# A change to a kernel

A Trainium2 kernel in Tile. Each change is traced through the code before it is run; then its result is given, and at the end why.

## The inputs

From the reference program:

~~~python
D_MODEL = 1024
BATCH = 1
SEQ = 256
DEPTH = 2
N_HEADS = 16
HEAD_DIM = 64
ATTN_DIM = N_HEADS * HEAD_DIM
ROT_DIM = HEAD_DIM // 4
ROPE_THETA = 500000.0
D_FF = 2816
FFN_RESIDUAL_WEIGHT = 0.5
N_A_LAYERS = DEPTH // 2
N_B_LAYERS = DEPTH - N_A_LAYERS
DILATION_PAIRS = ((128, 1), (512, 4), (2048, 16))
MOBA_BLOCK = 256
MOBA_TOPK = 3
MOBA_Q_CHUNK = 32
RMS_EPS = 1e-6
kernel_name = 'hybrid_dilated_moba_yoco'
_drawn_inputs = setup_inputs
def setup_inputs(seed: int = 0) -> dict:
    key = jax.random.key(seed)
    ks = jax.random.split(key, 18)
    f32 = jnp.float32
    def w(k, shape, fan_in):
        return jax.random.normal(k, shape, f32) * (fan_in ** -0.5)
    def gain(k, shape):
        return 1.0 + 0.02 * jax.random.normal(k, shape, f32)
    return {
        'x': jax.random.normal(ks[0], (BATCH, SEQ, D_MODEL), f32),
        'ffn1_norm': gain(ks[1], (DEPTH, D_MODEL)),
        'ffn1_w_gate': w(ks[2], (DEPTH, D_MODEL, D_FF), D_MODEL),
        'ffn1_w_up': w(ks[3], (DEPTH, D_MODEL, D_FF), D_MODEL),
        'ffn1_w_down': w(ks[4], (DEPTH, D_FF, D_MODEL), D_FF),
        'mix_norm': gain(ks[5], (DEPTH, D_MODEL)),
        'ffn2_norm': gain(ks[6], (DEPTH, D_MODEL)),
        'ffn2_w_gate': w(ks[7], (DEPTH, D_MODEL, D_FF), D_MODEL),
        'ffn2_w_up': w(ks[8], (DEPTH, D_MODEL, D_FF), D_MODEL),
        'ffn2_w_down': w(ks[9], (DEPTH, D_FF, D_MODEL), D_FF),
        'a_w_qkv': w(ks[10], (N_A_LAYERS, D_MODEL, 3 * ATTN_DIM), D_MODEL),
        'a_w_o': w(ks[11], (N_A_LAYERS, ATTN_DIM, D_MODEL), ATTN_DIM),
        'kv_norm': gain(ks[12], (D_MODEL,)),
        'kv_w': w(ks[13], (D_MODEL, 2 * ATTN_DIM), D_MODEL),
        'b_w_q': w(ks[14], (N_B_LAYERS, D_MODEL, ATTN_DIM), D_MODEL),
        'b_w_o': w(ks[15], (N_B_LAYERS, ATTN_DIM, D_MODEL), ATTN_DIM),
        'final_norm': gain(ks[16], (D_MODEL,)),
    }
def setup_inputs(seed=0):
    import zlib
    import numpy as np
    out = dict(_drawn_inputs(seed))
    spreads = {}
    factors = {'ffn1_norm': 4.464,
     'mix_norm': 6.527,
     'ffn2_norm': 5.076,
     'kv_norm': 8.0,
     'final_norm': 2.859}
    for name, (base, spread) in spreads.items():
        noise = np.random.default_rng([zlib.crc32(name.encode()), seed]).standard_normal(out[name].shape)
        drawn = base * np.exp(spread * noise) if base else spread * noise
        out[name] = __import__('jax').numpy.asarray(drawn.astype(out[name].dtype))
    for name, factor in factors.items():
        out[name] = (out[name] * factor).astype(out[name].dtype)
    return out
~~~

## The kernel

This version passes the check below.

~~~python
from contextlib import ExitStack
import numpy as np
import concourse.bass as bass
import concourse.tile as tile
from concourse import mybir
from concourse.masks import make_identity
from concourse._compat import with_exitstack
F32 = mybir.dt.float32
F32R = mybir.dt.float32r
AF = mybir.ActivationFunctionType
ALU = mybir.AluOpType
P = 128
S = 256
NT = S // P
D = 1024
KD = D // P
F = 2816
KF = F // P
H = 16
DH = 64
HG = 4
NG = H // HG
ROT = 16
HALF = ROT // 2
LEAD = 4
SEVEN = {f: {i: i + 1 for i in range(8)} for f in ("f20", "f21")}
SEVEN["f10"] = {0: 1, 1: 2, 2: 4, 4: 6, 5: 8, 7: 9}
SEVEN["f11"] = {0: 1, 1: 2, 3: 4, 4: 5, 5: 8, 6: 9, 7: 10}
EARLY = {"f10": {8 + 2 * i: 1 + i for i in range(4)}, "f20": {12: 6, 16: 7}, "f11": {6 + 2 * i: 1 + i for i in range(6)}, "f21": {12: 6, 16: 7}}
SPARE = {f: "x" if f == "f11" else "kx" for f in SEVEN}
EPS = 1e-6
SCALE = DH ** -0.5
BIG = 1e30
GAINS = [("ffn1_norm", 0), ("mix_norm", 0), ("ffn2_norm", 0), ("kv_norm", None),
         ("ffn1_norm", 1), ("mix_norm", 1), ("ffn2_norm", 1)]
def shape_constants():
    inv = np.float32(500000.0) ** (-np.arange(HALF, dtype=np.float32) / np.float32(HALF))
    ang = np.arange(S, dtype=np.float32)[:, None] * inv.astype(np.float32)[None, :]
    cos, sin = np.cos(ang).astype(np.float32), np.sin(ang).astype(np.float32)
    rot = np.zeros((NT, P, 2, ROT), np.float32)
    for t in range(NT):
        c, s = cos[t * P:(t + 1) * P], sin[t * P:(t + 1) * P]
        rot[t, :, 0] = np.concatenate([c, c], axis=1)
        rot[t, :, 1] = np.concatenate([-s, s], axis=1)
    diff = np.arange(S)[:, None] - np.arange(S)[None, :]
    causal = diff >= 0
    count = np.zeros((S, S), np.float32)
    for window, dil in ((128, 1), (512, 4), (2048, 16)):
        count += causal & (diff <= window) & (diff % dil == 0)
    masks = np.zeros((2, P, 3 * P), np.float32)
    for i, c in enumerate((count, causal.astype(np.float32))):
        with np.errstate(divide="ignore"):
            m = np.where(c > 0, np.log(np.maximum(c, 1)) / SCALE, -BIG).astype(np.float32)
        masks[i, :, :P] = m[:P, :P]
        masks[i, :, P:] = m[P:]
    return rot, masks
@with_exitstack
def trunk(ctx: ExitStack, tc: tile.TileContext, a: dict, out: bass.AP):
    nc = tc.nc
    PS = bass.MemoryType.PSUM
    const = ctx.enter_context(tc.tile_pool(name="const", bufs=1))
    rawp = ctx.enter_context(tc.tile_pool(name="rawp", bufs=4))
    wp = ctx.enter_context(tc.tile_pool(name="wp", bufs=8))
    xp = ctx.enter_context(tc.tile_pool(name="xp", bufs=1))
    ap_ = ctx.enter_context(tc.tile_pool(name="ap", bufs=22))
    ep = ctx.enter_context(tc.tile_pool(name="ep", bufs=5))
    pp = ctx.enter_context(tc.tile_pool(name="pp", bufs=2))
    sp = ctx.enter_context(tc.tile_pool(name="sp", bufs=4))
    accp = ctx.enter_context(tc.tile_pool(name="accp", bufs=5, space=PS))
    trp = ctx.enter_context(tc.tile_pool(name="trp", bufs=3, space=PS))
    dram = ctx.enter_context(tc.tile_pool(name="dram", bufs=1, space=bass.MemoryType.DRAM))
    def atile(shape, dt=F32, name="a"):
        return ap_.tile(shape, dt, tag="a", name=name)
    def acc(name):
        return accp.tile([P, 512], F32, tag="acc", name=name)
    def flat(ap):
        return ap.rearrange("p c n -> p (c n)")
    def parts_of(hi, lo, src, scale=1.0, later=None):
        def rest():
            if isinstance(scale, float):
                return nc.vector.tensor_sub(lo, src, hi.bitcast(F32))
            return nc.vector.scalar_tensor_tensor(lo, src, scale, hi.bitcast(F32), op0=ALU.mult, op1=ALU.subtract)
        first = nc.scalar.activation(hi, src, AF.Copy, scale=scale)
        (later or (lambda call: call()))(rest)
        return first
    def etile(name):
        return ep.tile([P, NT, S], F32, tag="e", name=name)
    def trt(name):
        return trp.tile([P, 512], F32, tag="tr", name=name)
    h = const.tile([P, NT, D], F32, name="h")
    gT = const.tile([P, len(GAINS) * KD], F32, name="gT")
    nc.scalar.dma_start(gT, a["gains"])
    BF16 = mybir.dt.bfloat16
    fill = atile([P, 512], BF16, name="fill")
    nc.vector.memset(fill, 1.0)
    busy = trt("busy")
    for i in range(8):
        nc.tensor.matmul(busy, fill[:, :P], fill, start=True, stop=True)
    ones = const.tile([P, P], F32, name="ones")
    nc.vector.memset(ones, 1.0)
    expo = const.tile([P, 1], F32, name="expo")
    nc.vector.memset(expo, -0.5)
    def table(func, after):
        scrap = sp.tile([P, 1], F32, tag="scrap", name="scrap")
        nc.scalar.activation(scrap, after, func, scale=0.0)
    table(AF.Silu, expo)
    ident = const.tile([P, P], F32, name="ident")
    make_identity(nc, ident)
    rot = const.tile([P, NT, 2, ROT], F32, name="rot")
    masks = const.tile([P, 2, 3 * P], F32, tag="late", name="masks")
    def late_constants():
        nc.sync.dma_start(rot, a["rot"].rearrange("t p c n -> p t c n"))
        nc.sync.dma_start(masks, a["masks"].rearrange("i p n -> p i n"))
    FREE = ((None, None), (None, None))
    def behind(ins, other):
        tc.add_manual_dep(ins.ins, other.ins.name, mybir.DependencyInfo(mybir.DependencyClass.NoSync, mybir.DependencyReason.DATA))
    def unit(name, k, n, srcs, later=FREE):
        raw = rawp.tile([P, k, n], F32, tag="raw", name=f"raw_{name}")
        for dst, src in srcs:
            loaded[:] = [nc.sync.dma_start(raw if dst is None else raw[:, :, dst], src)]
        return pieces_of(name, raw, k, n, later)
    def pieces_of(name, raw, k, n, later=FREE):
        pieces = []
        for j in range(0, k, 1024 // n):
            kk = min(1024 // n, k - j)
            wh = wp.tile([P, kk, n], F32R, tag="wh", name=f"wh_{name}_{j}")
            wl = wp.tile([P, kk, n], F32R, tag="wl", name=f"wl_{name}_{j}")
            r = raw[:, j:j + kk, :]
            parts = [nc.scalar.activation(wh, r, AF.Copy), nc.vector.tensor_sub(wl, r, wh.bitcast(F32))]
            firsts[:] = firsts[-1:] + parts[:1]
            for ins, other in zip(parts, later[bool(j)]):
                if other is not None:
                    behind(ins, other)
            for i in range(kk):
                pieces.append((wh[:, i, :], wl[:, i, :]))
        return pieces
    def rows(w, k0, k, c0, n):
        return w[k0 * P:(k0 + k) * P, c0:c0 + n].rearrange("(k p) n -> p k n", p=P)
    def product(accs, xh, xl, ws, first, last):
        for ac, (wh, wl) in zip(accs, ws):
            nc.tensor.matmul(ac, xh, wh, start=first(ac) if callable(first) else first, stop=False)
        for ac, (wh, wl) in zip(accs, ws):
            nc.tensor.matmul(ac, xh, wl, start=False, stop=False)
        for ac, (wh, wl) in zip(accs, ws):
            nc.tensor.matmul(ac, xl, wh, start=False, stop=last)
    def products_t(acs, wss, xs, first, last):
        for ac, ws in zip(acs, wss):
            for i, ((wh, wl), x) in enumerate(zip(ws, xs)):
                nc.tensor.matmul(ac, wh, flat(x), start=first and i == 0, stop=False)
        for ac, ws in zip(acs, wss):
            for i, ((wh, wl), x) in enumerate(zip(ws, xs)):
                nc.tensor.matmul(ac[:, :S], wl, x[:, 0, :], start=False, stop=last and i == len(ws) - 1)
    pairs, turned, firsts, loaded, powers = {}, [], [], [], []
    def gain(k, gi, name, src, tag="x"):
        if k % 2 == 0:
            pairs[tag] = xp.tile([P, 2, 2, S], F32R, tag=f"{tag}{k // 2}", name=f"x_{name}_{k}")
        x = pairs[tag][:, k % 2]
        g = gT[:, gi * KD + k:gi * KD + k + 1]
        rest = []
        turned[:] = [parts_of(x[:, 0, :], x[:, 1, :], src, g, rest.append), rest[0]()]
        return x
    class Rows:
        def __init__(self, xs):
            self.xs = xs
        def __getitem__(self, t):
            return [tuple(x[:, i, t * P:(t + 1) * P] for i in range(2)) for x in self.xs]
    class Norm:
        def __init__(self, gi, name, also=None):
            self.gi, self.name, self.also = gi, name, also
            self.x, self.x2, self.col, self.row, self.late, self.turns = [], [], None, None, [], []
        def scale(self, k, src):
            self.x.append(gain(k, self.gi, self.name, src))
        def queue(self, ins):
            if self.turns:
                behind(ins, self.turns[-1][1])
        def finish(self):
            v = sp.tile([P, NT], F32, tag="var", name=f"v_{self.name}")
            nc.vector.scalar_tensor_tensor(v, self.sums[:, :, 0], EPS, self.sums[:, :, 1], op0=ALU.add, op1=ALU.add)
            r = sp.tile([P, NT], F32, tag="rms", name=f"c_{self.name}")
            powers[:] = [nc.gpsimd.tensor_tensor(r, v, expo.to_broadcast([P, NT]), op=ALU.pow)]
            half = sp.tile([P, NT], F32, tag="half", name=f"half_{self.name}")
            self.queue(nc.vector.tensor_scalar_mul(half, r, 0.5))
            less = sp.tile([P, NT], F32, tag="less", name=f"less_{self.name}")
            self.queue(nc.vector.tensor_scalar_mul(less, r, -0.5))
            self.less = [less[:, t:t + 1] for t in range(NT)]
            self.col = [r[:, t:t + 1] for t in range(NT)]
            self.half = [half[:, t:t + 1] for t in range(NT)]
        def spread(self, bank=trt):
            ps = bank(f"row_{self.name}")[:, :S]
            for t in range(NT):
                if not t:
                    diag = etile(f"diag_{self.name}")[:, :, :P]
                self.queue(nc.vector.tensor_scalar_mul(diag[:, t], ident, self.col[t]))
                nc.tensor.matmul(ps[:, t * P:(t + 1) * P], ones, diag[:, t], start=True, stop=True)
            self.row = sp.tile([P, S], F32, tag="row", name=f"r_{self.name}", bufs=1)
            nc.vector.tensor_copy(self.row, ps)
        def part(self, t, c):
            if not c and not t:
                self.sums = sp.tile([P, NT, 2], F32, tag="sums", name=f"sums_{self.name}")
            junk = atile([P, 512], name=f"sq_{self.name}_{t}{c}")
            nc.scalar.activation(junk, h[:, t, c * 512:(c + 1) * 512], AF.Square, scale=D ** -0.5,
                                 accum_out=self.sums[:, t, c:c + 1])
        def turn(self, c):
            trs = []
            for j in range(2):
                tr = trt(f"x_{self.name}_{c}{j}")
                for i in range(2):
                    k = 4 * c + 2 * j + i
                    for t in range(NT):
                        nc.tensor.transpose(tr[:, (2 * i + t) * P:(2 * i + t + 1) * P], h[:, t, k * P:(k + 1) * P], ident)
                    src = tr[:, i * S:(i + 1) * S]
                    self.scale(k, src)
                    if self.also is not None:
                        self.x2.append(gain(k, self.also, f"{self.name}2", src, "kx"))
                self.turns.append(list(turned))
        def last(self):
            if self.late is not None:
                self.turn(1)
                self.late = None
                self.finish()
        def done(self, t, c):
            self.part(t, c)
            if (t, c) == (0, 1):
                self.turn(0)
    class Agenda:
        def __init__(self):
            self.now, self.calls = 0.0, []
            self.hot, self.behind = (), {}
        def mark(self, ins):
            self.behind[ins.ins.engine] = ins.ins.name
            return ins
        def queue(self, ins):
            name = self.behind.get(ins.ins.engine)
            if name is not None:
                tc.add_manual_dep(ins.ins, name, mybir.DependencyInfo(mybir.DependencyClass.NoSync, mybir.DependencyReason.DATA))
        def clear(self, ahead=1.4):
            for at, call, _ in self.calls:
                if call in self.hot and at <= self.now + ahead:
                    return at - self.now + 0.01
            return 0.0
        def after(self, wait, call, *args):
            self.calls.append((self.now + wait, call, args))
            self.calls.sort(key=lambda c: c[0])
        def soon(self, call):
            self.after(0.7, call)
        def freed(self, rest):
            self.after(0.7, lambda: self.mark(rest()))
        def run_next(self):
            at, call, args = self.calls.pop(0)
            self.now = max(self.now, at)
            call(*args)
        def run(self, steps):
            for cost in steps:
                if cost is None:
                    self.run_next()
                    continue
                self.now += cost
                while self.calls and self.calls[0][0] <= self.now:
                    self.run_next()
    class Pieces:
        def __init__(self, specs, agenda):
            self.specs, self.raws, self.parts, self.rest = specs, [], [], []
            self.agenda, self.asked = agenda, 0
        def load(self, u):
            while len(self.raws) <= min(u, len(self.specs) - 1):
                name, k, n, srcs = self.specs[len(self.raws)]
                raw = rawp.tile([P, k, n], F32, tag="raw", name=f"raw_{name}")
                for dst, src in srcs:
                    ins = nc.sync.dma_start(raw if dst is None else raw[:, :, dst], src)
                if len(self.raws) > 2:
                    copy_behind(ins)
                self.raws.append(raw)
        def split(self, i):
            end = 2 * len(self.specs)
            while self.asked <= min(i, end - 1):
                m = self.asked
                self.load(m // 2 + 2)
                self.asked += 1
                self.agenda.after(self.agenda.clear(), self.emit, m)
        def emit(self, i):
            end = 2 * len(self.specs)
            while len(self.parts) <= i:
                m = len(self.parts)
                u, j = divmod(m, 2)
                self.load(u + 2)
                name, k, n, _ = self.specs[u]
                k //= 2
                raw = self.raws[u][:, j * k:j * k + k]
                wh, wl = [wp.tile([P, k, n], F32R, tag=tag, name=f"{tag}_{name}_{j}") for tag in ("wh", "wl")]
                self.agenda.queue(nc.scalar.activation(wh, raw, AF.Copy))
                self.parts.append([(wh[:, r, :], wl[:, r, :]) for r in range(k)])
                self.rest.append(lambda wl=wl, raw=raw, wh=wh: self.agenda.queue(nc.vector.tensor_sub(wl, raw, wh.bitcast(F32))))
                while len(self.rest) > (m < end - 1):
                    self.rest.pop(0)()
        def __getitem__(self, i):
            self.split(i + LEAD)
            end = 2 * len(self.specs)
            self.emit(min(i + 1, end - 1))
            return self.parts[i]
    TURNED = [(0, 0, 0, 512), (1, 0, 0, 512), (0, 1, 0, 512), (1, 1, 0, 512)]
    STRAIGHT = [(0, 0, 0, 512), (0, 1, 0, 512), (1, 0, 0, 512), (1, 1, 0, 512)]
    def split(name, src, n):
        wh, wl = [wp.tile([P, n], F32R, tag=tag, name=f"{tag}_{name}") for tag in ("wh", "wl")]
        nc.scalar.activation(wh, src, AF.Copy)
        def rest():
            nc.vector.tensor_sub(wl, src, wh.bitcast(F32))
        return [(wh[:, i:i + 512], wl[:, i:i + 512]) for i in range(0, n, 512)], rest
    def weight_sums(raw):
        both = [raw[:, i, :].rearrange("p (c n) -> p c n", n=512) for i in range(2)]
        (t1, _), (t4, t2) = [(b[:, 0], b[:, 1]) for b in both]
        nc.vector.tensor_add(both[0], raw[:, :, 512:], raw[:, 0, :].rearrange("p (c n) -> p c n", n=512))
        nc.vector.tensor_add(t2, raw[:, 1, 512:], t1)
        nc.vector.tensor_add(t4, raw[:, 1, :512], t2)
    class Scratch:
        def __init__(self, name, w, us):
            self.w, self.us = w, us
            self.q = dram.tile([4, len(us), P, 512], F32, tag=f"q_{name}", name=f"q_{name}")
        def copy(self, i, other):
            for r in range(2):
                k = 2 * self.us[i] + r
                behind(nc.sync.dma_start(self.q[2 * r:2 * r + 2, i].rearrange("c p n -> p c n"), self.w[k * P:(k + 1) * P, :].rearrange("p (c n) -> p c n", n=512)),
                       other)
        def add(self, n):
            to, by = ((0, 1), (1, 3), (3, 0), (2, 3))[n]
            to, by = [self.q[i].rearrange("i (a b) n -> (i a) (b n)", b=4) for i in (to, by)]
            return nc.gpsimd.dma_start(to, by, accum_op=ALU.add, max_dma_last_dim=2048)
        def kept(self, i):
            return lambda r: self.q[2 * r:2 * r + 2, i].rearrange("c p n -> p c n")
    ready_of, copies, adds = {}, [], {}
    def scratch(name, w, us, ats):
        x = Scratch(f"{name}_{us[0]}", w, us)
        for i in range(len(us)):
            copies.append((x, i))
            ready_of.setdefault(name, {})[len(ready_of.get(name, {}))] = x.kept(i)
        for n, at in enumerate(ats):
            adds.setdefault(at, []).append((x, n))
    def copy_behind(other):
        if copies:
            x, i = copies.pop(0)
            x.copy(i, other)
    def add_at(at, other=None):
        for x, n in adds.pop(at, ()):
            ins = x.add(n)
            if other is not None:
                behind(ins, other)
    def pair_of_rows(name, w, u, needed=False):
        raw = rawp.tile([P, 2, D], F32, tag="raw", name=f"raw_{name}_{u}")
        if needed:
            nc.sync.dma_start(raw[:, 0, :512], w[2 * u * P:(2 * u + 1) * P, :512])
            nc.sync.dma_start(raw[:, 1, :], w[(2 * u + 1) * P:(2 * u + 2) * P, :])
        else:
            nc.sync.dma_start(raw, rows(w, 2 * u, 2, 0, D))
        return raw
    def sevenths(name, w, u, kept=None, home=None):
        raw = pair_of_rows(name, w, u, kept is not None)
        (b11,), one = split(f"{name}_{u}_a", raw[:, 0, :512], 512)
        one()
        (b21, b22), two = split(f"{name}_{u}_b", raw[:, 1, :], 1024)
        two()
        if kept is None:
            weight_sums(raw)
            both = [raw[:, i, :] for i in range(2)]
        elif home is None:
            raw = rawp.tile([P, 2, D], F32, tag="raw", name=f"raw_{name}_{u}_t")
            both = [raw[:, i, :] for i in range(2)]
        else:
            both = [xp.tile([P, D], F32, tag=f"x{home + i}", name=f"t_{name}_{u}_{i}") for i in range(2)]
        if kept is not None:
            for i in range(2):
                nc.sync.dma_start(both[i].rearrange("p (c n) -> p c n", n=512), kept(i))
        (w1, w3), three = split(f"{name}_{u}_c", both[0], 1024)
        three()
        (w4, w2), four = split(f"{name}_{u}_d", both[1], 1024)
        four()
        return b11, b21, b22, w1, w3, w2, w4
    def down(name, w, blocks, sums, scale, less, segs, done, tail=4, halved=False, ready={}, inside={}):
        seven = SEVEN[name[:3]]
        order = [u for u in range(KF // 2) if u not in seven.values()]
        order = [seven[i] if i in seven else order.pop(0) for i in range(KF // 2)]
        accs = {(t, c): acc(f"dn_{name}_{t}_{c}") for t, c, _, _ in segs}
        p1, p5, p7 = [trt(f"dn_{name}_p{i}") for i in (1, 5, 7)]
        p6 = acc(f"dn_{name}_p6")
        held, begun = [], []
        def begins(ac):
            new = all(ac is not b for b in begun)
            begun.append(ac)
            return new
        def lhs(k, t):
            return [blocks[k][:, i, t * P:(t + 1) * P] for i in range(2)]
        def cols(ws, c, o=0, n=512):
            return tuple(w[:, c * 512 + o:c * 512 + o + n] for w in ws)
        def close(t, c, ac, o=0, by=scale):
            hc = h[:, t, c * 512 + o:c * 512 + o + ac.shape[1]]
            nc.vector.scalar_tensor_tensor(hc, ac, by[t], hc, op0=ALU.mult, op1=ALU.add)
        def gather():
            close(0, 0, p1)
            u, v = [atile([P, 512], name=f"u_{name}_{i}") for i in range(2)]
            nc.scalar.activation(u, p1, AF.Copy)
            nc.vector.tensor_sub(u, p6, u)
            close(0, 1, u)
            close(0, 1, p5)
            nc.vector.tensor_add(v, p7, u)
            close(1, 0, v, by=less)
            close(1, 1, v)
            close(1, 1, p5)
        for i, u in enumerate(order):
            if i in inside:
                inside[i]()
            if i in seven:
                j = list(seven).index(i)
                b11, b21, b22, w1, w3, w2, w4 = sevenths(name, w, u, ready.get(j), None if j < 2 or SPARE[name[:3]] == "x" else 2 * (j % 2))
                a11, a12, a22 = lhs(2 * u, 0), lhs(2 * u + 1, 0), lhs(2 * u + 1, 1)
                s1, s2, s3, s4 = [[sums[j][:, i, n] for i in range(2)] for n in range(4)]
                last = j == len(seven) - 1
                for ac, x, b, mine in ((p1, a11, b11, True), (accs[0, 0], a12, b21, False), (accs[0, 1], s4, b22, False),
                                       (p5, s1, w1, True), (p7, s3, w3, True), (p6, s2, w2, True), (accs[1, 0], a22, w4, False)):
                    product([ac], *x, [b], begins, last and mine)
                if last:
                    gather()
                continue
            for n, ws in enumerate(unit(f"{name}_{u}", 2, D, [(None, rows(w, 2 * u, 2, 0, D))])):
                k = 2 * i + n
                if k < KF - tail:
                    for t in range(NT):
                        ends = halved and t == 1 and k == 2 * max(set(range((KF - tail) // 2)) - set(seven)) + 1
                        for cs in ([0], [1]) if ends else ([0, 1],):
                            product([accs[t, c] for c in cs], *lhs(2 * u + n, t), [cols(ws, c) for c in cs], begins, ends and cs == [1])
                else:
                    held.append((2 * u + n, ws, k == KF - tail, k == KF - 1))
        if halved:
            close(1, 1, accs[1, 1])
        for t, c, _, _ in segs:
            split_ = halved and (t, c) == (1, 1)
            for o, n in ((0, 256), (256, 256)) if split_ else ((0, 512),):
                ac = trt(f"dn_{name}_{t}_{c}_{o}")[:, :n] if split_ else accs[t, c]
                for k, ws, head, end in held:
                    product([ac], *lhs(k, t), [cols(ws, c, o, n)], split_ and head, end)
                close(t, c, ac, o)
                done(t, c, o, n)
    def joined(s, ac):
        first = nc.scalar.activation(s, ac[:, S:], AF.Copy)
        nc.vector.tensor_add(s, ac[:, :S], s)
        return first
    def ffn_blocks(name, wg, wu, wd, norm, opening=False):
        blocks, ready = [], ready_of.get(name, {})
        seven = SEVEN[name]
        pairs = list(seven.values())
        most = 4 if SPARE[name] == "x" else 8
        def both(f, pair):
            acs = [acc(f"{name}_{n}{f}") for n in "gu"]
            cols = slice(f % 2 * P, (f % 2 + 1) * P)
            products_t(acs, [[(wh[:, cols], wl[:, cols]) for wh, wl in w] for w in pair], norm.x, True, True)
            return acs
        def join(f, gate, up):
            if f % 2 == 0:
                joins[:] = [etile(f"j_{name}_{n}{f}") for n in "gu"]
            begun = [joined(s[:, f % 2], ac) for s, ac in zip(joins, (gate, up))]
            if f % 2:
                close(f // 2, *joins)
            return begun
        def close(p, g, u):
            nc.vector.tensor_mul(g, g, norm.row.rearrange("p (o s) -> p o s", o=1).to_broadcast([P, 2, S]))
            ins = nc.scalar.activation(g, g, AF.Silu)
            if units:
                behind(ins, firsts[-2])
            nc.vector.tensor_mul(g, g, u)
            for i in range(2):
                x = atile([P, 2, S], F32R, name=f"act_{name}_{2 * p + i}")
                parts_of(x[:, 0], x[:, 1], g[:, i])
                blocks.append(x)
            gs.append(g)
            if p in pairs[:most]:
                add_up(p, g)
        def add_up(u, g):
            s = pp.tile([P, 4, P], F32, tag="pT", name=f"s_{name}_{u}")
            a11, a21, a12, a22 = [g[:, i, t * P:(t + 1) * P] for i in range(2) for t in range(NT)]
            nc.vector.tensor_sub(s[:, 0], a21, a22)
            nc.vector.tensor_sub(s[:, 1], a11, s[:, 0])
            nc.vector.tensor_sub(s[:, 2], a21, a11)
            nc.vector.tensor_sub(s[:, 3], a12, s[:, 1])
            if len(sums) < 4:
                x = ap_.tile([P, 2, 4, P], F32R, tag=f"qk{'hl'[len(sums) % 2]}", name=f"sums_{name}_{u}", bufs=2)
            else:
                x = xp.tile([P, 2, 4, P], F32R, tag=f"{SPARE[name]}{len(sums) - 4}", name=f"sums_{name}_{u}")
            parts_of(x[:, 0], x[:, 1], s)
            sums.append(x)
        done, gs, sums, fresh, joins, units = [], [], [], [], [], []
        def close_all():
            if done and norm.row is None:
                norm.spread()
            for args in done:
                join(*args)
            done.clear()
        def open_four():
            fs = range(4)
            acs = [[(trt if i > 2 or (i == 2 and n == "u") else acc)(f"{name}_{n}{i}") for n in "gu"] for i in fs]
            xT = [xp.tile([P, 2, S], F32, tag=f"kx{i}", name=f"xT_{i}") for i in range(4)]
            raws = [[rawp.tile([P, 4, 512], F32, tag="raw", name=f"raw_{n}{i}") for n in "gu"] for i in range(2)]
            steps = [(0, 1), (1, 1), (2, 2), (4, 2), (6, 2)]
            for k, kk in steps:
                for queue, dst, src in ((nc.sync, xT[k // 2][:, k % 2:k % 2 + kk], a["xT"][:, k:k + kk, :]),
                                        (nc.sync, raws[k // 4][0][:, k % 4:k % 4 + kk], rows(wg, k, kk, 0, 512)),
                                        (nc.sync, raws[k // 4][1][:, k % 4:k % 4 + kk],
                                         rows(wu, k, kk, 0, 512))):
                    queue.dma_start(dst, src)
            nc.sync.dma_start(h, a["x"].rearrange("(t p) d -> p t d", p=P))
            ws = {}
            def wide(k, i, b):
                nc.tensor.matmul(acs[i][b], ws[k][b][0][:, i * P:(i + 1) * P], flat(norm.x[k]), start=k == 0, stop=False)
            def narrow(k, i, b):
                nc.tensor.matmul(acs[i][b][:, :S], ws[k][b][1][:, i * P:(i + 1) * P], norm.x[k][:, 0, :],
                                 start=False, stop=k == KD - 1)
            for k, kk in steps:
                ks = range(k, k + kk)
                for i in ks:
                    norm.scale(i, xT[i // 2][:, i % 2, :])
                if k % 2 == 0:
                    tiles = [[wp.tile([P, 2, 512], F32R, tag=tag, name=f"{tag}_{n}0_{k}") for tag in ("wh", "wl")] for n in "gu"]
                for (wh, wl), raw in zip(tiles, raws[k // 4]):
                    part, raw = slice(k % 2, k % 2 + kk), raw[:, k % 4:k % 4 + kk]
                    nc.scalar.activation(wh[:, part], raw, AF.Copy)
                    nc.vector.tensor_sub(wl[:, part], raw, wh[:, part].bitcast(F32))
                for i in ks:
                    ws[i] = [(wh[:, i % 2], wl[:, i % 2]) for wh, wl in tiles]
                if k + kk < KD:
                    for i in ks:
                        for call in (wide, narrow):
                            for b in range(2):
                                for f in fs:
                                    call(i, f, b)
            for c in range(2):
                for t in range(NT):
                    norm.part(t, c)
            norm.late = None
            norm.finish()
            for f in fs:
                for call in (wide, narrow):
                    for i in ks:
                        for b in range(2):
                            call(i, f, b)
                if f == 1:
                    norm.spread(acc)
                    units.append([unit(f"{name}_{n}4", KD, S, [(None, rows(w, 0, KD, 4 * P, S))]) for n, w in (("g", wg), ("u", wu))])
                for ins in join(f, *acs[f]):
                    if f == 3:
                        behind(ins, firsts[-2])
        if opening:
            open_four()
        for f in range(4 if opening else 0, KF, 2):
            later = [FREE] * 2
            if f == 2 and name in ("f20", "f21"):
                later = [((None, None), (norm.turns[1][0], norm.turns[2][1])), ((None, None), norm.turns[3])]
            elif f == 2 and name == "f11":
                later = [(norm.turns[3], norm.turns[3])] * 2
            ws = zip(*(units.pop() if units else
                       [unit(f"{name}_{n}{f}", KD, S, [(None, rows(w, 0, KD, f * P, S))], turn)
                        for n, w, turn in (("g", wg, later[0]), ("u", wu, later[1]))]))
            if f == 0:
                acs = [[(trt if i and n == "u" else acc)(f"{name}_{n}{i}") for n in "gu"] for i in range(2)]
                for k, pair in enumerate(ws):
                    if k == 1:
                        norm.last()
                    for i in range(2):
                        for ac, (wh, wl) in zip(acs[i], pair):
                            cols = slice(i * P, (i + 1) * P)
                            products_t([ac], [[(wh[:, cols], wl[:, cols])]], norm.x[k:k + 1], k == 0, k == KD - 1)
                if norm.col is None:
                    norm.finish()
                done += [(i, *acs[i]) for i in range(2)]
                continue
            pair = list(zip(*ws))
            if name == "f20" and f > 2:
                copy_behind(loaded[0])
            if f == 4:
                add_at(name, powers[0])
            for raw, kept in fresh:
                nc.sync.dma_start(kept, raw)
            fresh.clear()
            if f in EARLY[name]:
                j = EARLY[name][f]
                u = pairs[j]
                raw = pair_of_rows(f"{name}_s", wd, u)
                weight_sums(raw)
                sums_ = dram.tile([P, 2, D], F32, tag=f"t_{name}_{u}", name=f"t_{name}_{u}")
                ready[j] = lambda i, x=sums_: x[:, i, :].rearrange("p (c n) -> p c n", n=512)
                fresh.append((raw, sums_))
            for i in (f, f + 1):
                acs = both(i, pair)
                close_all()
                done.append((i, *acs))
        close_all()
        inside = {1 + i + i // 2: lambda u=u: add_up(u, gs[u]) for i, u in enumerate(pairs[most:])}
        return blocks, sums, ready, inside
    def ffn(name, layer, which, norm, after, opening=False):
        wg, wu, wd = (a[f"ffn{which}_w_{n}"][layer] for n in ("gate", "up", "down"))
        blocks, sums, ready, inside = ffn_blocks(name, wg, wu, wd, norm, opening)
        if which == 1:
            table(AF.Exp, blocks[-1][:, 0, 0:1].bitcast(F32))
        down(f"{name}_d", wd, blocks, sums, norm.half, norm.less, TURNED, lambda t, c, o, n: after.done(t, c),
             ready=ready, inside=inside)
    def out_x(name, pieces, base, blocks, norm, tail=3):
        accs = [acc(f"ot_{name}_{t}{c}") for t, c, _, _ in TURNED]
        def step(i, k, ws):
            t, c, _, _ = TURNED[i]
            product([accs[i]], *[blocks[k][:, j, t * P:(t + 1) * P] for j in range(2)],
                    [tuple(w[:, c * 512:(c + 1) * 512] for w in ws)], k == 0, k == KD - 1)
        for k in range(KD - tail):
            ws = pieces[base + k][0]
            while len(blocks) <= k:
                yield None
            for i in range(4):
                step(i, k, ws)
                yield 0.68
        held = [(k, pieces[base + k][0]) for k in range(KD - tail, KD)]
        while len(blocks) < KD:
            yield None
        for i, (t, c, _, _) in enumerate(TURNED):
            for k, ws in held:
                step(i, k, ws)
            hc = h[:, t, c * 512:(c + 1) * 512]
            nc.vector.tensor_add(hc, accs[i], hc)
            norm.done(t, c)
    def rotate(v, t, name):
        n = v.shape[1]
        cs = rot[:, t, 0:1, :].to_broadcast([P, n, ROT])
        sn = rot[:, t, 1:2, :].to_broadcast([P, n, ROT])
        ta = sp.tile([P, n, ROT], F32, tag="rota", name=f"ra_{name}", bufs=2)
        tb = sp.tile([P, n, ROT], F32, tag="rotb", name=f"rb_{name}", bufs=2)
        nc.vector.tensor_mul(ta, v[:, :, :ROT], cs)
        nc.vector.tensor_mul(tb[:, :, :HALF], v[:, :, HALF:ROT], sn[:, :, :HALF])
        nc.vector.tensor_mul(tb[:, :, HALF:], v[:, :, :HALF], sn[:, :, HALF:])
        nc.vector.tensor_add(v[:, :, :ROT], ta, tb)
    def attention(agenda, operands, mask, name, blocks, late):
        segs = [slice(t * P, t * P + (t + 1) * P) for t in range(NT)]
        owns = [slice(i * DH, (i + 1) * DH) for i in range(2)]
        sms, pTs, outs, heads = {}, {}, {}, []
        def scores(p):
            g, b = divmod(p, HG // 2)
            (hi, lo), _ = operands(g)
            ps = [trt(f"s_{name}{p}_{i}") for i in range(2)]
            for t, seg in enumerate(segs):
                for n, (q, k) in enumerate(((hi, hi), (hi, lo), (lo, hi))):
                    for i, own in enumerate(owns):
                        nc.tensor.matmul(ps[i][:, seg], q[own, b, t, :],
                                         k[own, 2 + b].rearrange("p t n -> p (t n)")[:, :(t + 1) * P],
                                         start=n == 0, stop=n == 2)
            nm = sp.tile([P, 2, NT], F32, tag="nm", name=f"nm_{name}{p}")
            ls = sp.tile([P, 2, NT], F32, tag="ls", name=f"ls_{name}{p}")
            for i in range(2):
                sm = sms[p, i] = atile([P, 3 * P], name=f"sm_{name}{p}_{i}")
                for t, seg in enumerate(segs):
                    agenda.mark(nc.vector.tensor_tensor_reduce(sm[:, seg], ps[i][:, seg], mask[:, seg], scale=-SCALE, scalar=3e38,
                                                               op0=ALU.add, op1=ALU.min, accum_out=nm[:, i, t:t + 1]))
                agenda.after(0.7 + 0.7 * i + late * (p == H // 2 - 1), soften, sm, nm[:, i], ls[:, i], late and p == H // 2 - 1)
        def soften(sm, nm, ls, queue):
            for t, seg in enumerate(segs):
                ins = nc.scalar.activation(sm[:, seg], sm[:, seg], AF.Exp, bias=nm[:, t:t + 1], scale=-1.0,
                                           accum_out=ls[:, t:t + 1])
                if queue:
                    agenda.queue(ins)
            agenda.after(1.3, scale, sm, ls)
        def scale(sm, ls):
            nc.vector.reciprocal(ls, ls)
            for t, seg in enumerate(segs):
                ins = nc.gpsimd.tensor_scalar(sm[:, seg], sm[:, seg], ls[:, t:t + 1], None, op0=ALU.mult)
            heads.append(ins)
            add_at(len(heads), ins)
            if len(heads) == H:
                for at in sorted(at for at in adds if isinstance(at, int)):
                    add_at(at, ins)
        def turn(p, i):
            tr = trt(f"pt_{name}{p}_{i}")[:, :3 * P]
            for n in range(3):
                nc.tensor.transpose(tr[:, n * P:(n + 1) * P], sms[p, i][:, n * P:(n + 1) * P], ident)
            pT = pTs[p, i] = pp.tile([P, 2, 3 * P], F32R, tag="pT", name=f"pT_{name}{p}_{i}")
            agenda.mark(parts_of(pT[:, 0], pT[:, 1], tr, later=agenda.freed))
        def values(p, own_heads=range(2)):
            g, b = divmod(p, HG // 2)
            vs = operands(g)[1]
            if own_heads[0] == 0:
                outs[p] = etile(f"o_{name}{p}")[:, 0]
            s = outs[p]
            for i in own_heads:
                pT = pTs[p, i]
                po = (acc if i == own_heads[0] else trt)(f"po_{name}{p}_{i}").rearrange("p (n s) -> p n s", n=2)
                v0, v1 = [flat(v[:, 2 * b + i]) for v in vs]
                nc.tensor.matmul(po, v0, pT[:, :, :S], start=True, stop=False)
                nc.tensor.matmul(po[:, :, P:], v1, pT[:, :, S:], start=False, stop=True)
                nc.scalar.activation(s[owns[i]], po[DH:, 0], AF.Copy)
                agenda.soon(lambda i=i, po=po: close(p, i, s, po))
        def close(p, i, s, po):
            for n in range(2):
                nc.vector.tensor_add(s[owns[i]], po[:DH, n], s[owns[i]])
            if i == 1:
                x = atile([P, 2, S], F32R, name=f"oT_{name}{p}")
                agenda.after(1.4, lambda: parts_of(x[:, 0], x[:, 1], s, later=lambda rest: agenda.soon(lambda: arrived(x, rest))))
        def arrived(x, rest):
            rest()
            blocks.append(x)
            if len(blocks) == KD:
                table(AF.Silu, x[:, 0, 0:1].bitcast(F32))
        return scores, turn, values
    def mixer(name, segs, plan, wo, mask, after, late=0.0):
        n = HG * DH
        blocks, heads, qks, vss = [], {}, {}, {}
        specs = []
        for i, (norm, x, parts) in enumerate(segs):
            ends = [0]
            for part in parts:
                ends.append(ends[-1] + part[3])
            for k0 in range(0, KD, 4):
                specs.append((f"{''.join(part[0] for part in parts)}{name}{i}_{k0}", 4, ends[-1],
                              [(slice(at, at + c), rows(w, k0, 4, c0, c)) for at, (_, w, c0, c, _) in zip(ends, parts)]))
        base = 2 * len(specs)
        specs += [(f"{name}o_{u}", 2, D, [(None, rows(wo, 2 * u, 2, 0, D))]) for u in range(KD // 2)]
        agenda = Agenda()
        pieces = Pieces(specs, agenda)
        scores, turn, values = attention(agenda, lambda g: (qks[g], vss.get(g)), mask, name, blocks, late)
        def turns(p):
            for i in range(2):
                turn(p, i)
        agenda.hot = (scores, turns)
        def turn_in(g, t):
            if t == 0:
                qks[g] = [ap_.tile([P, 4, NT, P], F32R, tag=f"qk{i}", name=f"qk{i}_{name}{g}", bufs=2) for i in "hl"]
            tr = trt(f"qt_{name}{g}_{t}")
            for i, kind in enumerate("qk"):
                s = heads[kind, g, t].rearrange("p a b -> p (a b)")
                for k in range(2):
                    at = (2 * i + k) * P
                    nc.tensor.transpose(tr[:, at:at + P], s[:, k * P:(k + 1) * P], ident)
            agenda.mark(parts_of(*[x[:, :, t, :] for x in qks[g]], tr.rearrange("p (k n) -> p k n", n=P), later=agenda.freed))
            if t == NT - 1:
                for wait, step, p in plan[g]:
                    if step == "v" and p < 4:
                        for i in range(2):
                            agenda.after(wait + 1.5 * i, values, p, [i])
                    else:
                        agenda.after(wait, {"s": scores, "t": turns, "v": values}[step], p)
        def evacuate(i, t, r, ac, parts):
            at, turned = 0, []
            wide = sum(c for kind, _, _, c, _ in parts if kind != "v")
            if wide:
                rt = atile([P, wide // DH, DH], name=f"rt_{name}{i}_{t}")
                nc.scalar.activation(flat(rt), ac[:, :wide], AF.Copy, scale=r)
                agenda.soon(lambda: rotate(rt, t, f"{name}{i}_{t}"))
            for kind, _, _, c, first in parts:
                for j in range(c // n):
                    src = ac[:, at:at + n]
                    if kind == "v":
                        v = atile([P, HG, 2, DH], F32R, name=f"vs_{name}{first + j}_{t}")
                        vss.setdefault(first + j, []).append(v)
                        parts_of(v[:, :, 0], v[:, :, 1], src.rearrange("p (j d) -> p j d", d=DH), r, later=agenda.soon)
                    else:
                        heads[kind, first + j, t] = rt[:, at // DH:at // DH + HG]
                        turned.append(first + j)
                    at += n
            for g in sorted(set(turned)):
                if ("q", g, t) in heads and ("k", g, t) in heads:
                    agenda.after(3.2, turn_in, g, t)
        def projections():
            for i, (norm, x, parts) in enumerate(segs):
                acs = [acc(f"{''.join(part[0] for part in parts)}_{name}{i}_{t}") for t in range(NT)]
                for k0 in range(0, KD, 4):
                    for t in range(NT):
                        if i == 0 and k0 == 0 and t == 1:
                            for seg in segs:
                                seg[0].last()
                        for k in range(k0, k0 + 4):
                            w = pieces[4 * i + k // 2][k % 2]
                            product([acs[t]], *x[t][k], [w], k == 0, k == KD - 1)
                            yield 0.68
                        if k0 + 4 == KD:
                            if norm.col is None:
                                norm.finish()
                            evacuate(i, t, norm.col[t], acs[t], parts)
        agenda.run(projections())
        agenda.run(out_x(f"{name}o", pieces, base, blocks, after))
    n0, n1, n2 = Norm(0, "n0"), Norm(1, "n1"), Norm(2, "n2")
    n3, n5, n6 = Norm(4, "n3", 3), Norm(5, "n5"), Norm(6, "n6")
    ffn("f10", 0, 1, n0, n1, opening=True)
    late_constants()
    xs = Rows(n1.x)
    w, n = a["a_w_qkv"][0], HG * DH
    qk = [(n1, xs, [("q", w, g * n, n, g), ("k", w, H * DH + g * n, n, g)]) for g in range(NG)]
    v = [(n1, xs, [("v", w, 2 * H * DH + g * n, 2 * n, g)]) for g in (0, 2)]
    def steps(g):
        return [(3.0, "s", 2 * g), (8.0, "s", 2 * g + 1), (11.0, "t", 2 * g), (13.8, "v", 2 * g),
                (16.5, "t", 2 * g + 1), (19.3, "v", 2 * g + 1)]
    def ending(at):
        return [(at + 2.8 * i + wait, step, 4 + i) for i in range(4) for wait, step in ((0.0, "t"), (2.4, "v"))]
    def scratches(name, w, *ats):
        us = list(SEVEN[name].values())
        for i, at in enumerate(ats):
            scratch(name, w, us[3 * i:3 * i + 3], at)
    scratches("f20", a["ffn2_w_down"][0], (4, 6, 8, 10), (12, 14, 16, 17))
    mixer("a", [qk[0], v[0], qk[1], qk[2], qk[3], v[1]],
          [steps(0), steps(1), [(2.5, "s", 4), (7.0, "s", 5)], [(2.2, "s", 6), (5.7, "s", 7)] + ending(7.4)],
          a["a_w_o"][0], masks[:, 0, :], n2, late=1.6)
    ffn("f20", 0, 2, n2, n3)
    ffn("f11", 1, 1, n3, n5)
    xkv, xq = Rows(n3.x2), Rows(n5.x)
    wq, wkv = a["b_w_q"][0], a["kv_w"]
    kv = [(n3, xkv, [("k", wkv, g * n, n, g), ("v", wkv, H * DH + g * n, n, g)]) for g in range(2)]
    q = [(n5, xq, [("q", wq, g * n, 2 * n, g)]) for g in (0, 2)]
    k2, v2 = [(n3, xkv, [(kind, wkv, c0 + 2 * n, 2 * n, 2)]) for kind, c0 in (("k", 0), ("v", H * DH))]
    scratches("f21", a["ffn2_w_down"][1], (2, 4, 6, 8), (10, 12, "f21", "f21"))
    mixer("b", [kv[0], q[0], kv[1], k2, q[1], v2],
          [steps(0), steps(1), [], [(2.0 + 2.3 * i, "s", 4 + i) for i in range(4)] + ending(7.4)],
          a["b_w_o"][0], masks[:, 1, :], n6)
    gfin = const.tile([P, D], F32, tag="late", name="gfin")
    nc.sync.dma_start(gfin, a["final_norm"].rearrange("(o d) -> o d", o=1).to_broadcast([P, D]))
    wd = a["ffn2_w_down"][1]
    blocks, sums, ready, inside = ffn_blocks("f21", a["ffn2_w_gate"][1], a["ffn2_w_up"][1], wd, n6)
    parts = [[], []]
    outs = [[None, None] for t in range(NT)]
    def finish_part(t, c, o, n):
        part = sp.tile([P, 1], F32, tag="ssqf", name=f"ssq_{t}_{c}_{o}", bufs=5)
        junk = atile([P, 512], name=f"sq_{t}_{c}_{o}")[:, :n]
        src = h[:, t, c * 512 + o:c * 512 + o + n]
        nc.scalar.activation(junk, src, AF.Square, scale=D ** -0.5, accum_out=part)
        parts[t].append(part)
        if o == 0:
            outs[t][c] = atile([P, 512], name=f"out_{t}_{c}")
        nc.vector.tensor_mul(outs[t][c][:, o:o + n], src, gfin[:, c * 512 + o:c * 512 + o + n])
        if c * 512 + o + n == D:
            finish(t)
    def finish(t):
        v = sp.tile([P, 1], F32, tag="varf", name=f"var_{t}")
        nc.gpsimd.tensor_scalar(v, parts[t][0], parts[t][1], EPS, op0=ALU.add, op1=ALU.add)
        for part in parts[t][2:]:
            nc.gpsimd.tensor_tensor(v, v, part, op=ALU.add)
        r = sp.tile([P, 1], F32, tag="rmsf", name=f"rms_{t}")
        nc.gpsimd.tensor_tensor(r, v, expo, op=ALU.pow)
        nc.scalar.activation(outs[t][0], outs[t][0], AF.Copy, scale=r)
        nc.vector.tensor_scalar_mul(outs[t][1], outs[t][1], r)
        for c in range(2):
            (nc.scalar, nc.sync)[c].dma_start(out[0, t * P:(t + 1) * P, c * 512:(c + 1) * 512], outs[t][c])
    down("f21_d", wd, blocks, sums, n6.half, n6.less, STRAIGHT, finish_part, halved=True, ready=ready, inside=inside)
_INS = ["ffn1_w_gate", "ffn1_w_up", "ffn1_w_down", "ffn2_w_gate", "ffn2_w_up", "ffn2_w_down",
        "a_w_qkv", "a_w_o", "kv_w", "b_w_q", "b_w_o", "final_norm"]
def kernel(**inputs):
    import concourse.bacc as bacc
    from concourse.bass_utils import run_bass_kernel_spmd
    nc = bacc.Bacc("TRN2", target_bir_lowering=False, num_devices=1, dynamic_dma_scratch_size=1024)
    rot, masks = shape_constants()
    x = np.asarray(inputs["x"])[0]
    xT = x.T.reshape(KD, P, S).transpose(1, 0, 2)
    rows = [np.asarray(inputs[n] if layer is None else inputs[n][layer]) for n, layer in GAINS]
    gains = np.concatenate([g.reshape(KD, P) for g in rows]).T
    arrays, args = {}, {}
    for name, v in [(n, inputs[n]) for n in _INS] + [("x", x), ("xT", xT), ("gains", gains), ("rot", rot), ("masks", masks)]:
        v = np.ascontiguousarray(v)
        arrays[f"in_{name}_dram"] = v
        args[name] = nc.dram_tensor(f"in_{name}_dram", v.shape, mybir.dt.from_np(v.dtype), kind="ExternalInput").ap()
    out = nc.dram_tensor("out_0_dram", (1, S, D), F32, kind="ExternalOutput").ap()
    with tile.TileContext(nc) as tc:
        trunk(tc, args, out)
    r = run_bass_kernel_spmd(nc, [arrays], core_ids=[0])
    return r.results[0]["out_0_dram"]
~~~

## The check

Each version is built for the chip and then run in the instruction-level simulator with its race detector on. The run must end, and the outputs must be finite and agree with the reference within bounds. A version can fail by a data race, a semaphore race, a deadlock, NaN or inf, wrong values, a read of memory that it has not written, or a refusal by the build. The simulator fills memory that was never written with NaN and refuses most reads of bytes that still belong to an earlier tile. Tile gives a tile its slot at its first write; tiles of one tag take their slots in the order in which the code first writes them, while other ready work may be reordered; a deadlock over slots is found when the kernel is built.

## Change 1, to the kernel above

~~~diff
--- before.py
+++ after.py
@@ -23,10 +23,9 @@
 ROT = 16
 HALF = ROT // 2
 LEAD = 4
-SEVEN = {f: {i: i + 1 for i in range(8)} for f in ("f20", "f21")}
+SEVEN = {f: {i: i + 1 for i in range(8)} for f in ("f20", "f11", "f21")}
 SEVEN["f10"] = {0: 1, 1: 2, 2: 4, 4: 6, 5: 8, 7: 9}
-SEVEN["f11"] = {0: 1, 1: 2, 3: 4, 4: 5, 5: 8, 6: 9, 7: 10}
-EARLY = {"f10": {8 + 2 * i: 1 + i for i in range(4)}, "f20": {12: 6, 16: 7}, "f11": {6 + 2 * i: 1 + i for i in range(6)}, "f21": {12: 6, 16: 7}}
+EARLY = {"f10": {8 + 2 * i: 1 + i for i in range(4)}, "f20": {14: 6, 18: 7}, "f11": {6 + 2 * i: 3 + i for i in range(5)}, "f21": {12: 6, 16: 7}}
 SPARE = {f: "x" if f == "f11" else "kx" for f in SEVEN}
 EPS = 1e-6
 SCALE = DH ** -0.5
@@ -797,6 +796,7 @@
     mixer("a", [qk[0], v[0], qk[1], qk[2], qk[3], v[1]],
           [steps(0), steps(1), [(2.5, "s", 4), (7.0, "s", 5)], [(2.2, "s", 6), (5.7, "s", 7)] + ending(7.4)],
           a["a_w_o"][0], masks[:, 0, :], n2, late=1.6)
+    scratches("f11", a["ffn1_w_down"][1], ["f20"] * 4)
     ffn("f20", 0, 2, n2, n3)
     ffn("f11", 1, 1, n3, n5)
     xkv, xq = Rows(n3.x2), Rows(n5.x)
~~~

### Trace

1. Hunks.
 - `SEVEN["f11"]` grows from seven entries to eight, {0:1 … 7:8}. This touches `sums`, `pairs`, `order`, `inside`, and tags `x0`..`x3`, `pT`, `e`.
 - `EARLY["f20"]` moves from f=12,16 to 14,18. `EARLY["f11"]` becomes {6:3, 8:4, 10:5, 12:6, 14:7}.
 - `scratches("f11", a["ffn1_w_down"][1], ["f20"] * 4)` is added after mixer a and before `ffn("f20", …)`. It touches a new DRAM tile `q_f11_1`, `copies`, `adds["f20"]` and `ready_of["f11"]`.

2. Eight sevens in `down`. The values 1..8 leave `order` as 0, 9, 10, so i=0..7 are sevens and i=8..10 are plain. With `tail=4`, k=16,17 (i=8) go straight into `accs` and k=18..21 are held. `accs[1,1]` first starts at i=8 through `begins`, and the held products follow with `first` False. p1, p5, p7 and p6 stop at j=7. The counts agree.

3. Sums for f11. `most` is 4, so u=1..4 are added inline and `inside` = {1:5, 2:6, 4:7, 5:8}. `sums[4]` is made at i=1 and read at i=4; `sums[5]` at i=2, read at 5; `sums[6]` at i=4, read at 6; `sums[7]` at i=5, read at 7. Tags x0..x3 are 2·2·256·4 = 4096 bytes, and a sums tile is 2·4·128·4 = 4096, so the slot fits. `n3.x` has its last read in the f=20 products, before `down`.

4. Do the `e` slots suffice? `gs[5]`..`gs[8]` are now read in `down`, and pair 9 wants two more tiles, six against five. The up tile of pair 9 therefore needs g5 released. The remaining reader of g5 is the four `tensor_sub` of `add_up(5)`, which need g5 and a `pT` slot; the `pT` tiles of u=1..4 are consumed by then. Those subs are ready without pair 9, and ready work may be reordered, so g5 can be freed. With g6, g7, g8, g9 and u9 the total is five. No certain cycle follows; some risk remains.

5. EARLY. For f20, loads at f=14 and 18 are flushed at 16 and 20, and f reaches 20, so both `fresh` stores are emitted. For f11, j=3..7 are stored by f=16, and j=0..2 come from `ready_of["f11"]`. Every j has a source.

6. The new scratch. `ats` is a tuple holding one list, so `us[0:3]` = [1, 2, 3] makes one `Scratch` with `q` of shape [4, 3, 128, 512]. Three entries go onto `copies`. Four adds, n=0..3, go under the single key "f20".
 Are older copies ahead of them? The f20 scratches queued six; `Pieces.load` calls `copy_behind` for raws 3..15, thirteen times, so `copies` is empty when the three arrive.

7. Who emits copies and adds? In `ffn_blocks`, `if name == "f20" and f > 2:` calls `copy_behind(loaded[0])`, which pops one per trip. Just after it stands `if f == 4:` with `add_at(name, powers[0])`.
 - f=0 takes `continue`, and f=2 emits no copy.
 - f=4: copy i=0 is emitted, then `add_at("f20")` pops all four adds.
 - f=6: copy i=1. f=8: copy i=2.

 So the adds are traced after one copy of three.

8. What does an add cover? `self.q[i].rearrange("i (a b) n -> (i a) (b n)", b=4)` takes the whole of `q[to]` and `q[by]`: all three i, 96 rows of 2048. For n=0, to=0 and by=1. Rows 32..95 belong to i=1 and 2, which nothing has written. The Trainium skill on DMA says an accumulating DMA reads its destination and writes it later, so both source and destination are read while unwritten.
 Could the later copies be moved ahead? Dependencies follow code order: the copies of i=1,2 overwrite bytes the adds read and wrote, so they stay behind. `behind` only adds ordering edges.

9. Aftermath. Copies at f=6 and f=8 then lay the raw quarters over `q[:, 1]` and `q[:, 2]`, with no further add. `sevenths` for u=2 and 3 in f11 would take raw quarters as w1, w3, w4, w2 in place of sums, so f11's output would be wrong even if the unwritten read went unnoticed.

10. Legality of the add: it is issued by `nc.gpsimd`, where accumulation is allowed, fp32 to fp32, with distinct quarters for source and destination. Nothing is refused there.

11. Weighing. Certain on every schedule: at f=4 of f20 the first accumulate reads two thirds of `q_f11_1` before any write. That is met in f20, well before the wrong sums in f11. A slot cycle from step 4 would come earlier, at build, but is only possible. NaN on the way or wrong values are the other faces of the same fault. The forecast is a read of memory never written.

Verdict before the run: it reads memory that it has not written, or goes out of bounds (chance of passing: 4 in 100).

### Result

The version produced NaN or inf.

~~~text
NonfiniteError: q_f11_1_3218 has 131072 nan elements, 66.66666666666666%
~~~

## Trying a fix

Steps 7 and 8 found this fault. In `q_f11_1_3218`, one quarter holds 3·128·512 = 196608 elements; the two entries not yet copied hold 131072, the 66.67% reported. The adds must follow the third copy, at f=8. The key "f21" has its copies in mixer b and can stay at f=4.

~~~diff
--- before.py
+++ after.py
@@ -571,5 +571,5 @@
             if name == "f20" and f > 2:
                 copy_behind(loaded[0])
-            if f == 4:
+            if f == (8 if name == "f20" else 4):
                 add_at(name, powers[0])
             for raw, kept in fresh:
~~~

In f20 the copies are traced at f=4, 6 and 8, and `copy_behind` stands before `add_at` within the trip, so all three entries are written before the first add and none is overwritten afterwards. The sevens j=0..2 of f11 then find finished quarters. The failing version was built, so the slot risk of step 4 mostly fell away. What remains is a changed schedule and the rounding of one more seventh in f11; both are small. Chance of passing: 88 in 100.

The patched version passed the check.

The run confirms that the adds traced at f=8, after the third copy, leave no NaN and give f11 right values; the patched version was not run on a chip. The patch cures the fault and keeps the whole change. It gives up the early start of the adds at f=4. By the code, calling `scratches("f11", …)` before mixer a would also do: thirteen `copy_behind` calls there cover nine entries. That was not run.

## Why change 1 failed

The deciding rule comes from the code: an add over a whole quarter has to be traced after every copy into it, because dependencies follow the order of the code and `behind` cannot turn it round. Before the change the line `if f == 4:` found no `"f20"` entry, and f21's copies were all emitted in mixer b. By the code a chip is harmed too (not run): f11 would use raw quarters for u=2 and 3.

The trace in hindsight. One count is false: step 11 has the first accumulate read two thirds of `q_f11_1` unwritten, but it reads only quarters 0 and 1. Two thirds of each is unwritten, and together that is one third of the tile. Steps 7 and 8 decided the case and hold. The verdict named an unwritten read, and the run reported the NaN that fills such bytes.

The doubt of step 4, whether six `e` tiles fit five slots, is settled as far as the check goes: the failing version was built and ran, and the patched version, with the same `SEVEN` and `EARLY` lines, passed. Step 9's raw quarters are a later effect of the same fault, and the patched version does not have it.

To carry over. When a scratch buffer is filled by copies handed out one per loop trip, and an accumulate over the whole buffer is hung on a fixed trip, count by hand how many copies have been issued by that trip, for each caller that uses the hook.
